# A change to a kernel

A Trainium2 kernel in Tile. Each change is traced through the code before it is run; then its result is given, and at the end why.

## The inputs

From the reference program:

~~~python
D_MODEL = 1024
BATCH = 1
SEQ = 512
DEPTH = 2
N_A_LAYERS = DEPTH // 2
N_B_LAYERS = DEPTH - N_A_LAYERS
N_DENSE_FFN = (DEPTH + 1) // 2
N_MOE_FFN = DEPTH // 2
S5_GROUP = 16
S5_GROUPS = D_MODEL // S5_GROUP
S5_STATE = 64
S5_DT_MIN = 1e-3
S5_DT_MAX = 1e-1
MLA_HEADS = 8
QK_NOPE = 128
QK_ROPE = 64
V_DIM = 128
Q_LORA = 256
KV_LORA = 128
ROPE_THETA = 10000.0
Q_BLOCK = 128
FFN_DIM = 2816
N_EXPERTS = 8
TOP_K = 2
EXPERT_DIM = 3584
ROUTE_BLOCK = 128
ALPHA = (2.0 * DEPTH) ** 0.25
BETA = (8.0 * DEPTH) ** -0.25
LN_EPS = 1e-5
RMS_EPS = 1e-6
kernel_name = 'yoco_s5_mla_moe_deepnorm'
~~~

The reference program's inputs, by name, type and shape:

~~~text
x: float32 [1, 512, 1024]
s5_lam_re: float32 [1, 64, 64]
s5_lam_im: float32 [1, 64, 64]
s5_log_step: float32 [1, 64]
s5_b_re: float32 [1, 64, 64, 16]
s5_b_im: float32 [1, 64, 64, 16]
s5_c_re: float32 [1, 64, 16, 64]
s5_c_im: float32 [1, 64, 16, 64]
s5_d: float32 [1, 1024]
s5_w_glu: float32 [1, 1024, 2048]
mla_q_w_a: float32 [1, 1024, 256]
mla_q_norm: float32 [1, 256]
mla_q_w_b: float32 [1, 256, 1536]
mla_o_w: float32 [1, 1024, 1024]
kv_w_a: float32 [1024, 192]
kv_norm: float32 [128]
kv_w_b: float32 [128, 2048]
ffn_w_in: float32 [1, 1024, 5632]
ffn_w_out: float32 [1, 2816, 1024]
moe_router: float32 [1, 1024, 8]
moe_w_in: float32 [1, 8, 1024, 7168]
moe_w_out: float32 [1, 8, 3584, 1024]
ln_g: float32 [2, 2, 1024]
ln_b: float32 [2, 2, 1024]
~~~

## The kernel

This version passes the check below. Parts that the changes do not touch are left out, as marked.

~~~python
import math
from contextlib import ExitStack
import concourse.bass as bass
import concourse.tile as tile
from concourse import mybir
F = mybir.dt.float32
R = mybir.dt.float32r
H = mybir.dt.float16
I32 = mybir.dt.int32
AF = mybir.ActivationFunctionType
OP = mybir.AluOpType
AX = mybir.AxisListType
D = 1024
KD = 8
SEQ = 512
TT = 4
G, NP, GC = 64, 64, 16
L = 8
NJ = SEQ // L
# ... lines 20 to 22 left out
NE = 8
# ... lines 24 to 39 left out
WS = 1024.0
XS = 16.0
HS = 16.0
GS = 16384.0
LNS = 608
# ... lines 45 to 51 stand in the diff
        self.t = [a, b]
    def __getitem__(self, key):
        k = key[1]
        if isinstance(k, slice):
            return self.t[k.start // 4][(key[0], slice(k.start % 4, k.start % 4 + k.stop - k.start)) + key[2:]]
        return self.t[k // 4][(key[0], k % 4) + key[2:]]
class Stream:
# ... lines 59 to 62 left out
    def load(self, upto, alloc=None):
        while self.loaded < min(upto, len(self.chunks)):
            i = self.loaded
            dst = alloc() if alloc else self.k.big.tile([128, 2048], F, name="raw", tag="r8", bufs=6)
            for ap, lo, hi, view in self.chunks[i]:
                d = dst[:, lo:hi]
                self.k.nc.sync.dma_start(view(d) if view else d, ap)
# ... lines 70 to 100 left out
class Kernel:
    def __init__(self, tc, A, out, dev=None):
        self.tc, self.nc, self.A, self.out = tc, tc.nc, A, out
        self.dev = dev or {}
        self.pools = []
        self.nps = 8
    def pool(self, name, side, **kw):
        p = self.tc.alloc_tile_pool(name=name, bufs=1, side=side, **kw)
        self.pools.append(p)
        return p
    def close(self):
        for p in reversed(self.pools):
            if not p._released:
                p.release()
# ... lines 115 to 130 left out
        self.before = p.tile([128, 128], H, name="before")
        nc.vector.tensor_scalar(self.before, jp, 0.0, None, op0=OP.is_gt)
# ... lines 133 to 157 left out
    def load_gb(self, layer, which, eng=None):
        g = self.gbp.tile([128, 2, D], F, name="gb", tag="gb", bufs=1)
        for i, n in enumerate(("ln_g", "ln_b")):
            src = self.A[n][layer, which]
            (eng or self.nc.gpsimd).dma_start(g[:, i], bass.AP(tensor=src.tensor, offset=src.offset, ap=[[0, 128], [1, D]]))
        self.gb = g
        self.junk = self.gbp.tile([128, D], mybir.dt.bfloat16, name="junk", tag="junk", bufs=1)
    def ln(self, x, sums, t=None, by=1.0):
        V = self.nc.vector
        m = self.ln_sq(x, sums)
        if t is not None:
# ... lines 169 to 171 left out
        if t is None:
            self.ln_norm([m], by)
        else:
            r, = self.rsqrt([m[2]], 1.0 / D, 1e-5 * by * by)
        yield
        if t is None:
# ... lines 178 to 181 left out
    def ln_sq(self, x, sums):
        nc = self.nc
        V = nc.vector
        nm = self.small([128, 1], "ln_nm")
        if sums.shape[1] == 2:
            V.tensor_scalar(nm, sums[:, 0:1], sums[:, 1:2], -1.0 / D, op0=OP.add, op1=OP.mult)
        else:
            V.tensor_reduce(nm, sums, axis=AX.X, op=OP.add)
            V.tensor_scalar(nm, nm, -1.0 / D, None, op0=OP.mult)
        ss = self.small([128, 1], "ln_ss")
        nc.scalar.activation(self.junk, x, AF.Square, bias=nm, accum_out=ss)
        return x, nm, ss
    def ln_norm(self, ms, by=1.0):
        nc = self.nc
        rs = self.rsqrt([ss for _, _, ss in ms], 1.0 / D, 1e-5 * by * by)
        nbs = [self.small([128, 1], "ln_nb") for _ in ms]
        for (x, nm, ss), r, nb in zip(ms, rs, nbs):
            nc.vector.tensor_mul(nb, nm, r)
        for (x, nm, ss), r, nb in zip(ms, rs, nbs):
            nc.scalar.activation(x, x, AF.Identity, scale=r, bias=nb)
    def ln_gb(self, x, cut=LNS):
        nc = self.nc
        g, b = self.gb[:x.shape[0], 0], self.gb[:x.shape[0], 1]
        for eng, c in ((nc.vector, slice(0, cut)), (nc.gpsimd, slice(cut, D)))[cut == 0:]:
            eng.tensor_mul(x[:, c], x[:, c], g[:, c])
            eng.tensor_add(x[:, c], x[:, c], b[:, c])
    def bank(self, name="ps"):
        return self.ps.tile([128, 512], F, name=name, tag="ps", bufs=self.nps)
    def transpose_tt(self, src, tt):
        nc = self.nc
        for hf in range(2):
            p = self.bank()
            for i in range(4):
                k = hf * 4 + i
                nc.tensor.transpose(p[:, i * 128:(i + 1) * 128], src[:, k * 128:(k + 1) * 128], self.ident)
# ... lines 217 to 222 left out
        for _ in range(n):
            self.nc.tensor.matmul(p, self.identr, self.identr[:, None].to_broadcast([128, 4, 128]), start=True, stop=True)
    def mm3(self, out, lh, ll, rh, rl, first, last, **kw):
        mm = self.nc.tensor.matmul
        mm(out, lh, rh, start=first, stop=False, **kw)
# ... lines 228 to 237 stand in the diff
            k = 2 * kp + j
            o = k % 4 * 512
            self.mm3(acc, self.xh[:, k, ts], self.xl[:, k, ts], w[0][:, o:o + 512], w[1][:, o:o + 512], k == 0, k == KD - 1)
    def glu_quarter(self, q, st, before=None):
        acc = [self.bank("glu") for _ in range(TT)]
        for kp in range(4):
            if kp % 2 == 0:
                w = st.get(2 * q + kp // 2, not before)
            if before:
                before(kp)
            for tt in range(TT):
                self.glu_mms(acc[tt], tt, kp, w)
                if kp == 3:
                    self.glu_evac(q, tt, acc[tt])
    def glu_last(self, st):
# ... lines 253 to 256 left out
        def mms(tt):
            acc[tt] = self.bank("glu")
            for kp in range(4):
                self.glu_mms(acc[tt], tt, kp, ws[kp // 2])
        def evac(tt):
            self.glu_evac(3, tt, acc.pop(tt))
            ln[tt] = self.ln(self.X[:, tt], self.lsum[:, tt],
                             room[:, tt % 2 * D:(tt % 2 + 1) * D] if tt in GLU_FAST else None)
# ... lines 265 to 276 left out
        do = {"M": mms, "E": evac, "s": lambda tt: next(ln[tt]), "T": lambda tt: self.transpose_tt(self.X[:, tt], tt),
              "c": conv, "a": half(0), "b": half(256)}
        for f, i in GLU_ORDER.split():
# ... lines 280 to 287 left out
    def ffn_chunks(self):
        w = self.A["ffn_w_in"][0].rearrange("(k p) (v f) -> p k v f", p=128, v=2)
        c = []
        for f in range(NF):
            c.append([(w[:, :, v, f * 128:(f + 1) * 128], v * 1024, (v + 1) * 1024,
                       lambda d: d.rearrange("p (k f) -> p k f", k=KD)) for v in range(2)])
        w = self.A["ffn_w_out"][0].rearrange("(f p) d -> p f d", p=128)
        for f in range(0, NF, 2):
            c.append([(w[:, f:f + 2], 0, 2048, lambda d: d.rearrange("p (f d) -> p f d", f=2))])
# ... lines 297 to 300 left out
    def ffn_f(self, f, w, t0, t1):
# ... lines 302 to 305 left out
        for v, p in enumerate((pg, pu)):
# ... lines 307 to 345 left out
    def out_mms(self, acc, a, tt, w, first, last):
        ts = slice(tt * 128, (tt + 1) * 128)
        for k in range(2):
            for hf in range(2):
                s = slice(k * D + hf * 512, k * D + (hf + 1) * 512)
                self.mm3(acc[hf], a[0][:, k, ts], a[1][:, k, ts], w[0][:, s], w[1][:, s], first and k == 0, last and k == 1)
    def residual(self, tt, acc, t=None):
        sums = self.small([128, 2], "res_s")
# ... lines 354 to 358 left out
    def mla_chunks(self):
# ... lines 360 to 362 left out
        for kk in range(2):
            c.append([(wk[:, 4 * kk:4 * kk + 4], 0, 768, lambda d: d.rearrange("p (k n) -> p k n", k=4)),
                      (wq[:, 4 * kk:4 * kk + 4], 768, 1792, lambda d: d.rearrange("p (k n) -> p k n", k=4))])
        wb = self.A["mla_q_w_b"][0].rearrange("(k p) (h n) -> p k h n", p=128, n=192)
        c.append([(wb[:, k, :, 128:192], k * 512, (k + 1) * 512, lambda d: d.rearrange("p (h n) -> p h n", n=64))
# ... lines 368 to 394 left out
    def mla_a(self, tt, wa):
# ... lines 396 to 414 left out
        k2 = kr[:, 0]
# ... lines 416 to 458 left out
    def mla_rope_t(self, tt):
        nc = self.nc
        ts = slice(tt * 128, (tt + 1) * 128)
        for hf in range(2):
            pt = self.ps.tile([128, 512], H, name="ps", tag="ps", bufs=8)
# ... lines 464 to 492 left out
    def mla_scores(self, h, qb, qk):
# ... lines 494 to 497 left out
        mm = nc.tensor.matmul
# ... lines 499 to 504 left out
    def mla_soft(self, qb, p):
        nc = self.nc
        n = (qb + 1) * 128
        nm = self.small([128, 1], "sm_m")
# ... lines 509 to 536 left out
    def mla_pv(self, h):
# ... lines 538 to 542 left out
        mm = nc.tensor.matmul
        mm(p, vh[:, 0, hs], ph[:, 0], start=True, stop=False)
        for kb in range(1, 4):
            s = slice(kb * 128, 512)
            self.mm3(p[:, s], vh[:, kb, hs], vl[:, kb, hs], ph[:, kb, s], pl[:, kb, s], False, False,
                     skip_group_check=True)
# ... lines 549 to 551 left out
    def mla(self, st):
# ... lines 553 to 613 left out
        pt = self.slot("pt", low=True)
        self.pt = [pt[:, :2048], pt[:, 2048:]]
# ... lines 616 to 621 left out
        part = {}
# ... lines 623 to 737 left out
    def route(self, lg):
# ... lines 739 to 748 left out
        s3 = [128, TT, NE]
# ... lines 750 to 774 left out
        pp = self.bank()
# ... lines 776 to 794 left out
        self.pr = p.tile([128, TT, NE], F, name="pr")
# ... lines 796 to 798 left out
        V.tensor_reduce(self.pr, t4, axis=AX.X, op=OP.add)
# ... lines 800 to 802 left out
        def late():
# ... lines 804 to 822 left out
            self.at = p.tile([128, 2 * NE], I32, name="at")
# ... lines 824 to 877 left out
    def where(self, r):
# ... lines 879 to 886 left out
        for s0 in range(0, cap, 128):
            n = min(128, cap - s0)
            ps = self.gbank()
# ... lines 890 to 915 left out
        for part, x in enumerate((self.xfh, self.xfl)):
# ... lines 917 to 990 left out
    def moe_out(self, i):
# ... lines 992 to 999 left out
        for ft in range(2):
# ... lines 1001 to 1007 left out
            for dt in range(KD):
                b, o = divmod(dt, 3)
                s = slice(ft * D + dt * 128, ft * D + (dt + 1) * 128)
                self.mm3(y[:, b, o * cap:(o + 1) * cap], woh[:, s], wol[:, s], hh, hl, first and o == 0, last,
                         skip_group_check=True)
# ... lines 1013 to 1037 left out
        for s0 in range(0, cap, 128):
# ... lines 1039 to 1050 left out
    def moe_sum(self):
# ... lines 1052 to 1062 left out
        sums, nm, ss, nb, sc = (self.hp.tile([128, TT], F, name="sum_" + n) for n in "abcde")
        self.sums = ss
# ... lines 1065 to 1090 left out
        for step in STEPS:
# ... lines 1092 to 1094 left out
    def moe(self, late):
# ... lines 1096 to 1103 left out
        for part in range(3):
# ... lines 1105 to 1115 left out
        at = [0] * len(PLAN)
        rows = []
# ... lines 1118 to 1135 left out
        for i in range(tot + 1):
# ... lines 1137 to 1153 left out
            if i > 0:
                self.moe_out(i - 1)
                r, c = MOE[i - 1]
                if c == NCH - 1 and r != LAST:
                    self.moe_y(r)
                    if r in self.ys:
                        rows.append(self.moe_rows(r))
                    if r == RANKS[0]:
                        rows += [self.where(q) for q in RANKS[1:]]
        for w in [rows] + work:
            for g in w:
                list(g)
    def finish(self):
# ... lines 1167 to 1174 left out
        sums = self.small([128, 2], "res_s")[:cap]
# ... lines 1176 to 1184 left out
        nc.gpsimd.indirect_dma_start(out=self.out.rearrange("b s d -> (b s) d"),
                                     out_offset=bass.IndirectOffsetOnAxis(ap=self.at[:cap, 2 * LAST:2 * LAST + 1], axis=0), in_=v, in_offset=None)
# ... lines 1187 to 1194 left out
        ps = self.gbank()
        nc.tensor.matmul(ps[:, :TT + 2], self.ones, bad, start=True, stop=True)
        nb = p.tile([128, 1], F, name="nb")
        V.tensor_reduce(nb, ps[:, :TT + 2], axis=AX.X, op=OP.add)
# ... lines 1199 to 1201 left out
    def general(self, flag):
        nc, tc, A = self.nc, self.tc, self.A
        V, mm = nc.vector, nc.tensor.matmul
        reg = nc.values_load(flag[0:1, 0:1], min_val=0, max_val=1,
                             skip_runtime_bounds_check_because="the result of a comparison")
        with tc.If(reg > 0):
            p = self.pool("general", "right")
            ps = self.pool("general_ps", None, space=bass.MemoryType.PSUM)
            X = self.X
            xt = p.tile([128, KD, 512], F, name="gxt")
            acc = p.tile([128, TT, D], F, name="gacc")
            self.gb = p.tile([128, 2, D], F, name="ggb")
            self.junk = p.tile([128, D], mybir.dt.bfloat16, name="gjunk")
            def bank():
                return ps.tile([128, 512], F, name="gp", tag="gp", bufs=8)
            def weights(src, c=slice(0, 512), t=None):
                t = p.tile([128, 512], F, name="gw0", tag="gw0", bufs=2) if t is None else t
                nc.sync.dma_start(t[:, c], src)
                return t
            def tile(name, *shape):
                return p.tile([128, *shape], F, name=name, tag=name, bufs=1)
            def tok(tt):
                return slice(tt * 128, (tt + 1) * 128)
            def flip(dst, src):
                for tt in range(TT):
                    for k in range(dst.shape[1]):
                        b = bank()
                        nc.tensor.transpose(b[:, :128], src[:, tt, tok(k)], self.ident)
                        V.tensor_copy(dst[:, k, tok(tt)], b[:, :128])
            def scaled(dst, src):
                for tt in range(TT):
                    V.tensor_scalar(dst[:, tt], src[:, tt], ALPHA, None, op0=OP.mult)
            def norm(rows, layer, which):
                for i, n in enumerate(("ln_g", "ln_b")):
                    src = A[n][layer, which]
                    nc.sync.dma_start(self.gb[:, i], bass.AP(tensor=src.tensor, offset=src.offset, ap=[[0, 128], [1, D]]))
                for tt in range(TT):
                    sums = self.small([128, 1], "fin_s")
                    V.tensor_reduce(sums, rows[:, tt], axis=AX.X, op=OP.add)
                    list(self.ln(rows[:, tt], sums))
            def gated(w_in, w_out, nf, gate):
                wi = w_in.rearrange("(k p) (v f) -> p k v f", p=128, v=2)
                wo = w_out.rearrange("(f p) d -> p f d", p=128)
                with tc.For_i(0, nf, 1) as f:
                    w = tile("gw", KD, 2, 128)
                    for v in range(2):
                        nc.sync.dma_start(w[:, :, v], wi[:, :, v, bass.ds(f * 128, 128)])
                    w2 = tile("gw2", D)
                    nc.sync.dma_start(w2, wo[:, bass.ds(f, 1)].rearrange("p o d -> p (o d)"))
                    b = [bank() for _ in range(2)]
                    for v in range(2):
                        for k in range(KD):
                            mm(b[v], w[:, k, v], xt[:, k], start=k == 0, stop=k == KD - 1)
# ... lines 1255 to 1257 left out
                    for tt in range(TT):
                        for hf in range(2):
                            y = bank()
                            mm(y, h[:, tok(tt)], w2[:, hf * 512:(hf + 1) * 512], start=True, stop=True)
                            a = acc[:, tt, hf * 512:(hf + 1) * 512]
                            if gate is None:
# ... lines 1264 to 1266 left out
            for dp in range(4):
                y = tile("gy", L, 2, 4, GC)
                nc.sync.dma_start(y.rearrange("p t i q c -> p (t i q c)"), self.YD[dp * 128:(dp + 1) * 128])
                for t0 in (0, 4):
                    b = bank()
                    for t in range(4):
                        nc.tensor.transpose(b[:, tok(t)], y[:, t0 + t].rearrange("j i q c -> j (i q c)"), self.ident)
# ... lines 1274 to 1285 stand in the diff
                    sg = tile("gh", 512)
                    nc.scalar.activation(sg, b[1][tt], AF.Sigmoid)
                    V.tensor_mul(sg, b[0][tt], sg)
                    V.scalar_tensor_tensor(X[:, tt, c], X[:, tt, c], ALPHA, sg, op0=OP.mult, op1=OP.add)
            norm(X, 0, 0)
            flip(xt, X)
# ... lines 1292 to 1298 left out
            for k in range(KD):
                w = weights(A["kv_w_a"][k * 128:(k + 1) * 128], slice(0, 192))
                weights(A["mla_q_w_a"][0, k * 128:(k + 1) * 128], slice(192, 448), w)
                for tt in range(TT):
                    mm(b[tt][:, :448], xt[:, k, tok(tt)], w[:, :448], start=k == 0, stop=k == KD - 1)
            gain = tile("ggain", 384)
            for n, c in (("kv_norm", slice(0, 128)), ("mla_q_norm", slice(128, 384))):
                src = A[n]
                nc.sync.dma_start(gain[:, c], bass.AP(tensor=src.tensor, offset=src.offset, ap=[[0, 128], [1, c.stop - c.start]]))
# ... lines 1308 to 1310 left out
            def rope(dst, src, tt):
                n = src.shape[1]
                t = tile("grope", 512)[:, :n * 64].rearrange("p (h v n) -> p h v n", h=n, v=2)
                for v in range(2):
                    V.tensor_mul(t[:, :, v], src[:, :, 1 - v], self.cs[:, tt, 1 + v, None].to_broadcast([128, n, 32]))
                    V.tensor_mul(dst[:, :, v], src[:, :, v], self.cs[:, tt, 0, None].to_broadcast([128, n, 32]))
# ... lines 1317 to 1337 left out
            for k in range(2):
                w = p.tile([128, 512], F, name="gw0", tag="gw0", bufs=2)
                nc.sync.dma_start(w.rearrange("p (h n) -> p h n", n=64), wb[:, k, :, 128:192])
                for tt in range(TT):
                    mm(b[tt], cT[:, k, tok(tt)], w, start=k == 0, stop=k == 1)
# ... lines 1343 to 1347 left out
            for h in range(HEADS):
                qT, kT, v = tile("gqt", 512), tile("gkt", 512), tile("gv", TT, 128)
                b = bank()
                for k in range(2):
                    mm(b, weights(wb[:, k, h, 0:128], slice(0, 128))[:, :128], cT[:, k], start=k == 0, stop=k == 1)
                nc.scalar.activation(qT, b, AF.Copy, scale=root)
                b = bank()
                mm(b, weights(wkv[:, h, 0], slice(0, 128))[:, :128], cT[:, 2], start=True, stop=True)
                V.tensor_copy(kT, b)
                w = weights(wkv[:, h, 1], slice(0, 128))
                for tt in range(TT):
                    b = bank()
                    mm(b[:, :128], cT[:, 2, tok(tt)], w[:, :128], start=True, stop=True)
# ... lines 1361 to 1364 left out
                for qb in range(TT):
                    n = (qb + 1) * 128
                    b = bank()
                    mm(b[:, :n], qT[:, tok(qb)], kT[:, :n], start=True, stop=False)
                    mm(b[:, :n], qrT[:, tok(qb)], krT[:, :n], start=False, stop=True)
# ... lines 1370 to 1372 left out
                    nm, s = self.small([128, 1], "gnm"), self.small([128, 1], "gsm")
                    V.tensor_reduce(nm, e[:, :n], axis=AX.X, op=OP.max, negate=True)
                    nc.scalar.activation(e[:, :n], e[:, :n], AF.Exp, bias=nm, accum_out=s)
# ... lines 1376 to 1383 left out
                    for kb in range(qb + 1):
                        mm(b[:, :128], v[:, kb], pT[:, kb], start=kb == 0, stop=kb == qb)
                    V.tensor_copy(xt[:, h, tok(qb)], b[:, :128])
            for c in (slice(0, 512), slice(512, 1024)):
                b = [bank() for _ in range(TT)]
                for k in range(KD):
                    w = weights(A["mla_o_w"][0, k * 128:(k + 1) * 128, c])
                    for tt in range(TT):
                        mm(b[tt], xt[:, k, tok(tt)], w, start=k == 0, stop=k == KD - 1)
# ... lines 1393 to 1400 left out
            for tt in range(TT):
                b = bank()
                for k in range(KD):
                    mm(b[:, :NE], xt[:, k, tok(tt)], wr[:, k], start=k == 0, stop=k == KD - 1)
# ... lines 1405 to 1407 left out
            s3 = [128, TT, NE]
            emb = em[:, None, :].to_broadcast(s3)
            m, ix, g = ([tile(f"g{n}{i}", TT) for i in range(2)] for n in ("m", "ix", "g"))
            for i in range(2):
                V.tensor_reduce(m[i], lt, axis=AX.X, op=OP.max)
                V.tensor_tensor(eq, lt, m[i][:, :, None].to_broadcast(s3), op=OP.is_equal)
                V.tensor_mul(eq, eq, emb)
                V.tensor_reduce(ix[i], eq, axis=AX.X, op=OP.min)
                if i == 0:
                    V.tensor_tensor(oh, emb, ix[0][:, :, None].to_broadcast(s3), op=OP.is_equal)
# ... lines 1418 to 1423 left out
            V.tensor_mul(G, oh, g[0][:, :, None].to_broadcast(s3))
            V.tensor_tensor(oh, emb, ix[1][:, :, None].to_broadcast(s3), op=OP.is_equal)
            V.tensor_mul(oh, oh, g[1][:, :, None].to_broadcast(s3))
# ... lines 1427 to 1433 left out
            ps.release()
            p.release()
    def s5_loads(self):
        nc = self.nc
        A = self.A
        p = self.r2
        self.b = p.tile([128, 2, 32, GC], F, name="b")
# ... lines 1441 to 1448 left out
        for i, n in enumerate(("s5_b_re", "s5_b_im")):
            nc.scalar.dma_start(self.b[:, i], A[n][0].rearrange("(g r) p c -> (r p) g c", r=2))
        self.bz = self.big.tile([128, 2 * 16 * 64 + GC], F, name="s5_bz", tag="r8", bufs=6)
# ... lines 1452 to 1454 left out
        for i, n in enumerate(("s5_c_re", "s5_c_im")):
            src = A[n][0].rearrange("g c p -> (g c) p").rearrange("(k q) p -> q k p", q=128)
            for r in range(2):
                nc.sync.dma_start(self.cin[:, i, :, r], src)
        x = A["x"][0].rearrange("(j t) d -> j t d", t=L)
        self.xj = []
        for q in range(2):
            t = self.wp.tile([128, 4096], F, name="xj", tag="wf", bufs=2)[:NJ].rearrange("j (t d) -> j t d", t=L)
            for c in (0, 256):
                nc.sync.dma_start(t[:, :, c:c + 256], x[:, :, q * 512 + c:q * 512 + c + 256])
            self.xj.append(t)
    def s5_tile(self, name, shape=(128, 32), dtype=F):
        return self.r2.tile(list(shape), dtype, name="s5_" + name)
    def s5_params(self):
        nc = self.nc
        V = nc.vector
        T = self.s5_tile
# ... lines 1472 to 1474 left out
        ps = self.bank()
        nc.tensor.transpose(ps[:, :96], self.prm_in, self.ident[:96, :96])
        prm = T("prm", (128, 3, 32))
        V.tensor_copy(prm, ps[:, :96].rearrange("p (a g) -> p a g", a=3))
        lr, li, ls = prm[:, 0], prm[:, 1], prm[:, 2]
        def expm1(x, nm):
            c, n, r, q, s, e = (T(nm + str(i)) for i in range(6))
# ... lines 1482 to 1495 left out
        th = T("th")
        V.tensor_mul(th, li, dt)
        k = T("k")
# ... lines 1499 to 1503 left out
        w = self.w = T("w", (128, 4, 32))
        sh = T("sh")
        nc.scalar.activation(w[:, 2], th, AF.Sin)
        nc.scalar.activation(sh, th, AF.Sin, scale=0.5)
        a = T("a")
        V.tensor_mul(a, lr, dt)
        em1, mag = expm1(a, "em")
        cm1 = T("cm1")
# ... lines 1512 to 1514 left out
        P = self.pw = self.r1.tile([128, 3, 4, 32], F, name="s5_pw")
        m1 = T("m1")
# ... lines 1517 to 1520 left out
        t = T("t", (128, 2, 32))
        den = T("den", (128, 2, 32))
# ... lines 1523 to 1525 left out
        f = T("f", (128, 4, 32))
# ... lines 1527 to 1535 left out
        V.tensor_scalar(f[:, 1], f[:, 2], -1.0, None, op0=OP.mult)
        for i in range(3):
            if i:
                re, im = P[:, i - 1, 0], P[:, i - 1, 2]
                V.tensor_mul(t[:, 0], re, re)
                V.tensor_mul(t[:, 1], im, im)
# ... lines 1542 to 1548 stand in the diff
    def s5_phases(self, mag):
        P = self.nc.gpsimd
        t = self.s5_tile("pt", (128, 2, 32))
        c = self.wp2 = self.s5_tile("wp", (128, 9, 4, 32))
        P.tensor_copy(c[:, 0, 0:3:2], self.w[:, 0:3:2])
        for i in range(9):
# ... lines 1555 to 1573 left out
    def s5_decay(self):
        self.dec = self.big.tile([128, 32, NJ], F, name="dec", tag="r8", bufs=6)
        self.nc.scalar.activation(self.dec, self.m8[:, :, None].to_broadcast([128, 32, NJ]), AF.Copy)
        self.nc.vector.memset(self.dec[:, :, 0:1], 0.0)
    def s5_e(self, eng, h):
        E = self.big.tile([128, 2, 16, NJ], F, name="s5_E", tag="r8", bufs=6)
        eng.memset(E[:, 0, :, 0:1], 1.0)
        eng.memset(E[:, 1, :, 0:1], 0.0)
        for i in range(6):
            n = 1 << i
            self.cmul(eng, E[:, :, :, n:2 * n], E[:, :, :, 0:n], self.wp2[:, 3 + i, :, h * 16:h * 16 + 16], 0, 16)
        return E
    def power(self, eng, i, h):
# ... lines 1587 to 1593 stand in the diff
        for g in range(g0, g1, step):
# ... lines 1595 to 1601 stand in the diff
            xs = x[:, :, s]
            eng.tensor_mul(t, self.swap(xs), ci[:, :, s, None].to_broadcast(sh))
            if n >= 64 and eng is self.nc.vector:
                for i in range(step):
                    eng.scalar_tensor_tensor(dst[:, :, g + i], x[:, :, g + i], one[:, 0, g + i:g + i + 1], t[:, :, i],
                                             op0=OP.mult, op1=OP.add)
                continue
            eng.tensor_mul(dst[:, :, s], xs, cr[:, :, s].to_broadcast(sh))
            eng.tensor_add(dst[:, :, s], dst[:, :, s], t)
    @staticmethod
    def swap(x):
        return bass.AP(tensor=x.tensor, offset=x.offset + x.ap[1][0], ap=[x.ap[0], [-x.ap[1][0], 2]] + list(x.ap[2:]))
    def s5_u(self):
        nc = self.nc
        xg = self.big.tile([128, 2048], F, name="s5_xg", tag="r8", bufs=6)[:NJ]
        xg = xg.rearrange("j (v g t c) -> j v g t c", v=2, t=L, c=GC)
        def copy(b):
            nc.scalar.activation(xg[:, b % 2], self.xj[b // 4][:, :, b % 4 * 128:(b % 4 + 1) * 128].rearrange(
                "j t (g c) -> j g t c", c=GC), AF.Copy)
# ... lines 1621 to 1624 left out
        for b in range(8):
# ... lines 1626 to 1631 left out
            nc.scalar.activation(self.U[:, b * 8:(b + 1) * 8], p.rearrange("p (g j) -> p g j", g=8), AF.Copy)
    def s5_a(self, eng, h):
        A = self.wp.tile([128, 2, 16, L * GC], F, name="s5_A", tag="wf", bufs=2)
        at = lambda t0, t1: A[:, :, :, t0 * GC:t1 * GC]
        hs = slice(h * 16, h * 16 + 16)
        pw = lambda i: self.power(eng, i, h)
        self.cmul(eng, at(7, 8), self.bb[:, :, hs], pw(0), 0, 16)
        self.cmul(eng, at(6, 7), at(7, 8), pw(0), 0, 16)
        self.cmul(eng, at(4, 6), at(6, 8), pw(1), 0, 16)
        self.cmul(eng, at(0, 4), at(4, 8), pw(2), 0, 16, one=self.pw[:, 2, :, hs])
        return A
    def s5_in(self, h, A, E):
        nc = self.nc
        V = nc.vector
        S = self.S
        V.memset(S[:, :, h * 16:h * 16 + 16, 0:1], 0.0)
# ... lines 1648 to 1657 left out
        for b in range(4):
            q = self.bank()
            for hh in range(2):
# ... lines 1661 to 1663 left out
                for i in range(2):
                    g = (h * 16 + b * 4 + hh * 2 + i) * 2
                    for part in range(2):
                        o = ((hh * 2 + i) * 2 + part) * 64
                        for par in range(2):
                            rows = slice(par * 64, par * 64 + 64)
                            nc.tensor.matmul(q[rows, o:o + 64], at[:, i, part, rows], self.U[:, g + par],
                                             start=True, stop=True)
            u = q.rearrange("p (g a j) -> p a g j", a=2, j=64)[:, :, :, 0:NJ - 1]
            s = S[:, :, h * 16 + b * 4:h * 16 + b * 4 + 4, 1:NJ]
            self.turn(s, u, E[:, :, b * 4:b * 4 + 4, 1:NJ], True)
# ... lines 1675 to 1682 stand in the diff
        for part in range(2):
            op = V.tensor_add if back == (part == 0) else V.tensor_sub
            op(dst[:, part], dst[:, part], t[:, part])
    def s5_scan(self, h, E):
        V = self.nc.vector
        hs = slice(h * 16, h * 16 + 16)
        dec = self.dec[:, hs].rearrange("p g j -> p (g j)")
        for part in range(2):
            s = self.S[:, part, hs].rearrange("p g j -> p (g j)")
            V.tensor_tensor_scan(s, dec, s, 0.0, op0=OP.mult, op1=OP.add)
        for b in range(4):
            s = self.S[:, :, h * 16 + b * 4:h * 16 + b * 4 + 4, 1:NJ]
            self.turn(s, s, E[:, :, b * 4:b * 4 + 4, 1:NJ], False)
    def s5_c(self):
        nc = self.nc
        for part in range(2):
            for hf in range(2):
# ... lines 1700 to 1704 left out
                for par in range(2):
                    rows = slice(par * 64, par * 64 + 64)
                    nc.scalar.activation(self.O[rows, part, hf * 16:hf * 16 + 16, 0:GC], pv[rows, :, par], AF.Copy,
                                         scale=-1.0 if part else 1.0)
    def s5_o(self, eng, h):
        hs = slice(h * 16, h * 16 + 16)
        ot = lambda l0, l1: self.O[:, :, hs, l0 * GC:l1 * GC]
        for i, n in enumerate((1, 2, 4)):
            self.cmul(eng, ot(n, 2 * n), ot(0, n), self.power(eng, i, h), 0, 16, conj=True, one=self.pw[:, i, :, hs])
    def s5_dd(self):
        V = self.nc.vector
        p = self.r2
        eye = p.tile([128, 2 * GC], F, name="s5_eye")
        V.tensor_reduce(eye, self.ident.rearrange("p (q c) -> p c q", q=4), axis=AX.X, op=OP.add)
        dr = p.tile([8, 2, 4, 2, GC], F, name="s5_dr")
        d4 = self.d8.rearrange("k (v q c) -> k v q c", v=2, c=GC)
        ps = self.bank()
        for v in range(2):
            V.tensor_copy(dr[:, v], d4[:, v, :, None].to_broadcast([8, 4, 2, GC]))
            self.nc.tensor.transpose(ps[:, v * 8:v * 8 + 8], dr[:, v].rearrange("k q s c -> k (q s c)"), self.ident[:8, :8])
        self.dd = self.r3.tile([128, 2, 8, 2 * GC], F, name="s5_dd")
        sh = [128, 2, 8, 2 * GC]
        dq = ps[:, :16].rearrange("p (v k) -> p v k", v=2)
        V.tensor_tensor(self.dd, dq[:, :, :, None].to_broadcast(sh), eye[:, None, None, :].to_broadcast(sh), op=OP.mult)
    def s5_bz(self, h):
        hs = slice(h * 16, h * 16 + 16)
        for par in range(2):
            rows = slice(par * 64, par * 64 + 64)
            self.nc.scalar.activation(self.bz[rows, GC:].rearrange("p (a g s c) -> p a g s c", a=2, s=4, c=GC)[:, :, :, 2 * par],
                                      self.bb[rows, :, hs], AF.Copy)
    def s5_t(self, h):
        self.T[h] = self.r1.tile([128, 32, 128], F, name="s5_T", tag="s5_T", bufs=1)
        return self.T[h]
    def s5_k(self, h):
        nc = self.nc
        mm = nc.tensor.matmul
        T = self.T[h]
        K = self.big.tile([128, 2, 4, 128], F, name="s5_K", tag="r8", bufs=6)
        for v in range(2):
            b = self.bank()
            for k in range(4):
# ... lines 1746 to 1748 left out
                O = [self.O[:, :, h * 16 + pr] for pr in prs]
                own, late = ([[self.bz[:, part * 1024 + pr * 64 + sh:part * 1024 + pr * 64 + sh + 64]
                               for part in range(2)] for pr in prs] for sh in (GC, 0))
                for w in range(2):
                    mm(o[w], own[w][0], O[w][:, 0], start=True, stop=False, tile_position=(0, w * 64))
                mm(b[:, k * 128:k * 128 + 2 * GC], self.ident, self.dd[:, v, h * 4 + k], start=False, stop=False,
                   skip_group_check=True)
                for part in range(2):
                    for w in range(2):
                        mm(o[w][:, GC:], late[w][part], O[w][:, part, :128 - GC], start=False, stop=False,
                           tile_position=(0, w * 64), skip_group_check=True)
                for w in range(2):
                    mm(o[w], own[w][1], O[w][:, 1], start=False, stop=True, tile_position=(0, w * 64))
            nc.scalar.activation(K[:, v], b.rearrange("p (k n) -> p k n", k=4), AF.Copy)
        for t in range(0, 128, 32):
            for w in range(4):
# ... lines 1765 to 1788 stand in the diff
        nc.gpsimd.dma_start(self.YD[dp * 128:(dp + 1) * 128], y.rearrange("p t i q c -> p (t i q c)"))
    def s5_xt(self, h):
        t = self.big.tile([128, 2, 4, 512], H, name="xt", tag="r8", bufs=6)
        self.xh.t[h], self.xl.t[h] = t[:, 0], t[:, 1]
    def s5_act(self, dp):
        nc = self.nc
        y = self.ydt.pop(dp)
        for t0 in (0, 4):
            p = self.bank()
            if dp % 2:
                pt = p.rearrange("p (r j t) -> p t r j", t=4, r=2)
                pv = p.rearrange("p (r j t) -> p r j t", t=4, r=2)
            else:
                pt = p.rearrange("p (t r j) -> p t r j", t=4, r=2)
                pv = p.rearrange("p (t r j) -> p r j t", t=4, r=2)
            for t in range(4):
                nc.tensor.transpose(pt[:, t], y[:, t0 + t].rearrange("j i q c -> j (i q c)"), self.ident)
            hi, lo = (x[:, 2 * dp:2 * dp + 2].rearrange("p r (j t) -> p r j t", t=L)[:, :, :, t0:t0 + 4]
                      for x in (self.xh, self.xl))
            nc.scalar.activation(hi, pv, AF.Copy)
            nc.vector.tensor_sub(lo, pv, hi)
    def run(self):
        nc, tc = self.nc, self.tc
        phases = self.dev.get("phases", "all")
        self.consts()
        dram = self.pool("scratch", None, space=bass.MemoryType.DRAM)
# ... lines 1815 to 1823 stand in the diff
        self.big = self.pool("big", "left")
        if phases != "moe":
            V = nc.vector
            self.r1 = self.pool("s5_1", "right")
            self.U = self.r1.tile([128, G, NJ], F, name="s5_U")
            self.S = self.r1.tile([128, 2, 32, NJ], F, name="s5_S")
            self.O = self.r1.tile([128, 2, 32, L * GC], F, name="s5_O")
            self.r3 = self.pool("s5_3", "right")
            self.r2 = self.pool("s5_2", "right")
            self.T, self.ydt = {}, {}
# ... lines 1834 to 1852 left out
            E.append(self.s5_e(nc.gpsimd, 1))
            self.s5_bz(1)
            self.r2.release()
# ... lines 1856 to 1859 left out
            self.s5_y(0)
            self.s5_o(V, 1)
            self.s5_y(1)
            self.T.clear()
# ... lines 1864 to 1867 left out
            del A1
            st.convert(1)
            self.s5_act(0)
            self.s5_act(1)
            self.s5_k(1)
# ... lines 1873 to 1880 stand in the diff
            self.r3.release()
            self.s5_xt(1)
            self.X = self.pool("x", "left").tile([128, TT, D], F, name="X")
            nc.sync.dma_start(self.X, self.A["x"][0].rearrange("(t p) d -> p t d", p=128))
            self.gbp = self.pool("gb", "left")
            self.tp = self.pool("glu_t", "left")
            self.lsum = self.small([128, TT, 4], "lsum", bufs=1)
# ... lines 1888 to 1897 stand in the diff
            self.r1.release()
            self.load_gb(0, 0, nc.sync)
            self.sl = self.pool("s8_low", "right")
            self.sp = self.pool("s8", "right")
            self.h = {}
            self.glu_quarter(1, st)
            def ahead(kp):
                if kp == 2:
# ... lines 1906 to 1916 left out
            self.sp.release()
        else:
            self.X = self.pool("x", "left").tile([128, TT, D], F, name="X")
# ... lines 1920 to 1932 left out
            self.sp.release()
# ... lines 1934 to 1936 left out
        keep, late = self.route(self.lg)
# ... lines 1938 to 1941 left out
        self.ps.release()
        self.hp = self.pool("moe_h", "right")
        self.pg = self.pool("psG", None, space=bass.MemoryType.PSUM)
        self.py = self.pool("psY", None, space=bass.MemoryType.PSUM)
# ... lines 1946 to 1948 left out
        self.moe(late)
        flag = self.finish()
        self.va = None
        self.hp.release()
        self.sl.release()
        self.op.release()
        self.xep.release()
        self.py.release()
        self.pg.release()
        self.wp.release()
        self.general(flag)
        self.close()
def body(tc, A, out, dev=None):
    with tc.manual_schedule():
        Kernel(tc, A, out, dev).run()
_INS = ['x', 's5_lam_re', 's5_lam_im', 's5_log_step', 's5_b_re', 's5_b_im', 's5_c_re', 's5_c_im',
        's5_d', 's5_w_glu', 'mla_q_w_a', 'mla_q_norm', 'mla_q_w_b', 'mla_o_w', 'kv_w_a', 'kv_norm', 'kv_w_b',
# ... lines 1966 to 1972 left out
def kernel(**inputs):
# ... lines 1974 to 1981 left out
    outs = [nc.dram_tensor(f"out_{i}_dram", s, mybir.dt.from_np(_np.dtype(d)), kind="ExternalOutput").ap()
            for i, (s, d) in enumerate(_OUTS)]
# ... lines 1984 to 1987 left out
~~~

## The check

Each version is built for the chip and then run in the instruction-level simulator with its race detector on. The run must end, and the outputs must be finite and agree with the reference within bounds. A version can fail by a data race, a semaphore race, a deadlock, NaN or inf, wrong values, a read of memory that it has not written, or a refusal by the build. The simulator fills memory that was never written with NaN and refuses most reads of bytes that still belong to an earlier tile. Tile gives a tile its slot at its first write; tiles of one tag take their slots in the order in which the code first writes them, while other ready work may be reordered; a deadlock over slots is found when the kernel is built.

## Change 1, to the kernel above

~~~diff
--- before.py
+++ after.py
@@ -45,7 +45,7 @@
 PS = 1024.0
 GLU_FAST = (2, 3)
 MLA_ORDER = "O0 R0 s0 s0 O1 R1 s1 s0 s1 O2 R2 s2 s1 s2 T0 O3 R3 s3 s2 s3 p0 T1 s3 g0 a0 T2 a1 A0 T3 a2 A1 r0 a3 q0 A2 r1 v0 q1 v1 t0 A3 r2 v2 t1 q2 r3 k0 v3 t2 q3 t3"
-GLU_ORDER = "M0 c2 E0 s0 M1 M2 E1 s1 s0 s1 s0 s1 T0 E2 s2 s2 T1 M3 E3 s2 s3 s3 s3 a0 T2 T3 a1 b0 c4 c3 b1"
+GLU_ORDER = "M0 c2 E0 s0 M1 M2 E1 s1 s0 s1 s0 s1 M3 T0 E2 s2 s2 T1 E3 s2 s3 s3 s3 a0 a1 T2 T3 b0 c4 c3 b1"
 RSQRT = 519526879.0
 class Halves:
     def __init__(self, a, b):
@@ -228,10 +228,15 @@
         mm(out, lh, rl, start=False, stop=False, **kw)
         mm(out, ll, rh, start=False, stop=last, **kw)
     def glu_chunks(self):
-        w = self.A["s5_w_glu"][0].rearrange("(k g r c) (v n) -> k r g c v n", k=4, r=2, c=GC, v=2)
-        return [[(w[kp, r, :, :, v, q * 256:(q + 1) * 256], o + v * 256, o + (v + 1) * 256, None)
-                 for kp in (k2, k2 + 1) for r in range(2) for v in range(2) for o in ((kp - k2) * 1024 + r * 512,)]
+        return [[(src, o + v * 256, o + (v + 1) * 256, view)
+                 for kp in (k2, k2 + 1) for r in range(2) for v in range(2) for o in ((kp - k2) * 1024 + r * 512,)
+                 for src, view in self.glu_rows(kp, r, v * D + q * 256, 256)]
                 for q in range(4) for k2 in (0, 2)]
+    def glu_rows(self, kp, r, c, n):
+        w = self.A["s5_w_glu"][0]
+        row = 2 * D
+        return [(bass.AP(tensor=w.tensor, offset=w.offset + (kp * 16 + i * 8 + (r ^ i)) * GC * row + c,
+                         ap=[[2 * GC * row, 4], [row, GC], [1, n]]), lambda d, i=i: d[i * 64:i * 64 + 64]) for i in range(2)]
     def glu_mms(self, acc, tt, kp, w):
         ts = slice(tt * 128, (tt + 1) * 128)
         for j in range(2):
@@ -1274,12 +1279,13 @@
                     V.tensor_copy(xt[:, 2 * dp:2 * dp + 2].rearrange("p r (j t) -> p r t j", t=L)[:, :, t0:t0 + 4],
                                   b.rearrange("p (t r j) -> p r t j", t=4, r=2))
             nc.sync.dma_start(X, A["x"][0].rearrange("(t p) d -> p t d", p=128))
-            wg = A["s5_w_glu"][0].rearrange("(k g r c) (v n) -> k r g c v n", k=4, r=2, c=GC, v=2)
             for c in (slice(0, 512), slice(512, 1024)):
                 b = [[bank() for _ in range(TT)] for _ in range(2)]
                 for k in range(KD):
                     for v in range(2):
-                        w = weights(wg[k // 2, k % 2, :, :, v, c])
+                        w = p.tile([128, 512], F, name="gw0", tag="gw0", bufs=2)
+                        for src, view in self.glu_rows(k // 2, k % 2, v * D + c.start, 512):
+                            nc.sync.dma_start(view(w), src)
                         for tt in range(TT):
                             mm(b[v][tt], xt[:, k, tok(tt)], w, start=k == 0, stop=k == KD - 1)
                 for tt in range(TT):
@@ -1542,7 +1548,7 @@
                 V.tensor_sub(P[:, i, 0], t[:, 0], t[:, 1])
                 V.scalar_tensor_tensor(P[:, i, 2], re, 2.0, im, op0=OP.mult, op1=OP.mult)
             V.tensor_scalar(P[:, i, 1::2], P[:, i, 2, None, :].to_broadcast([128, 2, 32]), -1.0, None, op0=OP.mult)
-        self.pwp = self.pt.tile([128, 3, 4, 32], F, name="s5_pwp")
+        self.pwp = self.pp.tile([128, 3, 4, 32], F, name="s5_pwp")
         nc.scalar.activation(self.pwp, P, AF.Copy)
         self.bb = self.r3.tile([128, 2, 32, GC], F, name="s5_bb")
         self.cmul(V, self.bb, self.b, f, 0, 32)
@@ -1587,7 +1593,7 @@
         return (self.pwp if eng is self.nc.vector else self.pw)[:, i, :, h * 16:h * 16 + 16]
     def cmul(self, eng, dst, x, cf, g0, g1, conj=False, one=None):
         n = x.shape[3]
-        step = min(g1 - g0, 512 // n)
+        step = min(g1 - g0, (256 if eng is self.nc.vector else 512) // n)
         cr = cf[:, 0, None, :, None]
         ci = cf[:, 2:4] if conj else cf[:, 1:3]
         nm = "s5_ctv" if eng is self.nc.vector else "s5_ctp"
@@ -1595,7 +1601,7 @@
             s = slice(g, g + step)
             sh = [128, 2, step, n]
             if eng is self.nc.vector:
-                t = self.pt.tile([128, 2, 512], F, name=nm, tag=nm, bufs=1)[:, :, :step * n]
+                t = self.pt.tile([128, 2, 256], F, name=nm, tag=nm, bufs=1)[:, :, :step * n]
             else:
                 t = self.r3.tile([128, 2, 512], F, name=nm, tag=nm, bufs=1)[:, :, :step * n]
             t = t.rearrange("p a (g n) -> p a g n", n=n)
@@ -1675,8 +1681,7 @@
     def turn(self, dst, x, E, back):
         V = self.nc.vector
         sh = list(x.shape)
-        t = self.pt.tile([128, 2, 512], F, name="s5_ctv", tag="s5_ctv", bufs=1).rearrange(
-            "p a (i n) -> p (a i n)", n=4 * NJ)[:, :8 * NJ]
+        t = self.pt.tile([128, 2, 256], F, name="s5_ctv", tag="s5_ctv", bufs=1).rearrange("p a n -> p (a n)")
         t = t.rearrange("p (a g n) -> p a g n", a=2, g=4)[:, :, :, :sh[3]]
         V.tensor_mul(t, self.swap(x), E[:, 1, None].to_broadcast(sh))
         V.tensor_mul(dst, x, E[:, 0, None].to_broadcast(sh))
@@ -1765,24 +1770,36 @@
                 (nc.gpsimd if h and w == 3 else nc.sync).dma_start(T[t:t + 32, w * 8:w * 8 + 8, t:],
                                   K[w * 32:w * 32 + 32, :, :, :128 - t].rearrange("p a b n -> p (a b) n"))
     def s5_y(self, dp):
-        nc = self.nc
-        mm = nc.tensor.matmul
-        y = self.r1.tile([128, L, 2, 4, GC], F, name="s5_y", tag="s5_y", bufs=2)
+        self.s5_ys(dp, self.s5_yt(dp))
+    def s5_yt(self, dp):
+        mm = self.nc.tensor.matmul
         T = self.T[dp // 2]
-        halves = [slice(par * 64, par * 64 + 64) for par in range(2)]
+        ps = []
         for i in range(2):
             dt = 2 * dp + i
             p = self.bank()
             for q in range(4):
-                pr = dt * 4 + q
-                c = slice(q * 128, (q + 1) * 128)
-                for par, rows in enumerate(halves):
-                    mm(p[rows, c], self.U[:, 2 * pr + par], T[:, (q % 2 * 2 + par) * 8 + q // 2 * 4 + dt % 4], start=True, stop=False,
-                       tile_position=(0, par * 64))
-                for part in range(2):
-                    for par, rows in enumerate(halves):
-                        mm(p[rows, c], self.S[rows, part, pr, 0:NJ], self.O[rows, part, pr], start=False,
-                           stop=part == 1, tile_position=(par * 64, par * 64))
+                for par in range(2):
+                    o = (par ^ i) * 64
+                    mm(p[o:o + 64, q * 128:(q + 1) * 128], self.U[:, 2 * (dt * 4 + q) + par],
+                       T[:, (q % 2 * 2 + par) * 8 + q // 2 * 4 + dt % 4], start=q == 0, stop=False,
+                       tile_position=(0, o), skip_group_check=True)
+            ps.append(p)
+        return ps
+    def s5_ys(self, dp, ps):
+        nc = self.nc
+        mm = nc.tensor.matmul
+        y = self.r1.tile([128, L, 2, 4, GC], F, name="s5_y", tag="s5_y", bufs=2)
+        for q in range(4):
+            for part in range(2):
+                for i, p in enumerate(ps):
+                    pr = (2 * dp + i) * 4 + q
+                    for par in range(2):
+                        rows = slice(par * 64, par * 64 + 64)
+                        o = (par ^ i) * 64
+                        mm(p[o:o + 64, q * 128:(q + 1) * 128], self.S[rows, part, pr, 0:NJ], self.O[rows, part, pr],
+                           start=False, stop=part == 1 and q == 3, tile_position=(par * 64, o), skip_group_check=True)
+        for i, p in enumerate(ps):
             nc.scalar.activation(y[:, :, i].rearrange("j t q c -> j q t c"),
                                  p.rearrange("j (q t c) -> j q t c", q=4, t=L), AF.Gelu_apprx_tanh)
         self.ydt[dp] = y
@@ -1815,9 +1832,8 @@
         self.XD = dram.tile([SEQ + 128, D], F, name="XD")
         self.YD = dram.tile([SEQ, D], F, name="YD")
         if phases != "moe":
-            self.ps = self.pool("psS", None, space=bass.MemoryType.PSUM)
-            self.nps = 5
-            self.pt = self.pool("psT", None, space=bass.MemoryType.PSUM)
+            self.pp, self.pt, self.ps = (self.pool("ps" + n, None, space=bass.MemoryType.PSUM) for n in "ptS")
+            self.nps = 6
         else:
             self.ps = self.pool("psA", None, space=bass.MemoryType.PSUM)
         self.wp = self.pool("w", "right")
@@ -1873,8 +1889,9 @@
             self.bz = None
             self.s5_scan(1, E[1])
             E = self.dec = None
-            self.pt.release()
-            self.ps.release()
+            self.pwp = None
+            for p in (self.ps, self.pt, self.pp):
+                p.release()
             self.nps = 8
             self.ps = self.pool("psA", None, space=bass.MemoryType.PSUM)
             st.load(2)
@@ -1888,10 +1905,11 @@
             def before(kp):
                 if kp == 2:
                     self.s5_y(2)
-                    self.s5_y(3)
+                    late = self.s5_yt(3)
                     self.s5_act(2)
+                    self.s5_ys(3, late)
+                if kp == 3:
                     self.s5_act(3)
-                if kp == 3:
                     st.convert(3)
             self.glu_quarter(0, st, before)
             self.T = None
~~~

### Trace

1. The hunks, in order.
- `GLU_ORDER`: M3 moves ahead of T0; a1 moves ahead of T2 and T3. Touches tag `ps`, `X`, `xh`/`xl`.
- `glu_chunks`/`glu_rows`: each weight DMA becomes two 64-partition DMAs with group index `r ^ i`.
- `general`: the same rows into `gw0`.
- `pwp` moves to a new PSUM pool `pp`.
- `cmul`, `turn`: `s5_ctv` shrinks to [128, 2, 256]; the VectorE step halves.
- `s5_y` splits into `s5_yt` and `s5_ys`; output quadrants become `(par ^ i) * 64`; `start=q == 0`.
- `run`: three PSUM pools, `nps = 6`; release order `ps`, `pt`, `pp`.
- `before`: `s5_yt(3)`, `s5_act(2)`, `s5_ys(3, late)`; `s5_act(3)` moves to kp 3.

2. PSUM space. `pwp` is 3·4·32·4 = 1536 bytes, one bank. `s5_ctv` is 2·256·4 = 2048 bytes, one bank. With 6 `ps` banks the sum is 8 × 2048 = 16384 bytes, the full partition. The old sum was 1 + 2 + 5 = 8. The pools are made as `pp`, `pt`, `ps` and released in reverse. `pwp` is written by `nc.scalar.activation(self.pwp, P, AF.Copy)` in fp32 before `power` reads it. It fits.

3. `cmul` and `turn`. For VectorE, n = 16 gives step 16, n = 32 gives 8, n = 64 gives 4; in `s5_e`, which runs on GpSimd, n = 1 to 32 gives at most step·n = 512. Every step divides 16 and 32. In `turn`, "(a n)" is 512 elements, split as 2 × 4 × 64, the same 8·NJ view as before. GpSimd keeps its SBUF tile. No slice overruns.

4. Does the weight permutation match the new y layout? Bank i, partitions o..o+63 (index j), columns (q, t, c) hold group 2(dt·4+q)+par with o = (par ^ i)·64. So y partition half r holds parity r ^ i. The transpose in `s5_act` gives partitions (i, q, c) and columns (r, j); `xh[:, 2dp + r]` at partition (i, q, c) is group 16dp + 8i + 2q + (r ^ i). `glu_rows` starts at group kp·16 + i·8 + (r ^ i), steps two groups four times, then 16 rows. kp 0, r 0: i = 0 gives groups 0, 2, 4, 6; i = 1 gives 9, 11, 13, 15. kp 3, r 0, i 1: 57 to 63, last row 1023. In `load`, `view(d)` takes `d[i*64:i*64+64]`, so both halves get written. `general` reads `YD` in the same layout. The layouts agree.

5. Accumulation flags. The Trainium skill, "PSUM — Partial Sum Buffer", states that a first matmul clears the written-bits of the whole bank on the quadrants it writes, and later matmuls overwrite where bits are clear. At q = 0, par 0 and par 1 each carry `start=True` on different quadrant pairs. q = 1 to 3 overwrite fresh columns. The `s5_ys` matmuls carry `start=False` and add. `tile_position=(0, o)` and `(par * 64, o)` match the operand start partitions. The sums are right if the writes are ordered.

6. Do two row tiles meet on one bank and quadrant? The same page warns that TensorE writes from different row tiles of one tiling mode into one bank × quadrant collide, and that different quadrants of a bank may be accessed together. In `s5_ys` the sequence per (q, part) is: bank 0 row 0 partitions 0–63; bank 0 row 64 partitions 64–127; bank 1 row 0 partitions 64–127; bank 1 row 64 partitions 0–63. In bank 0, partitions 0–63 see row tile 0 only; in bank 1, partitions 0–63 see row tile 64 only. Each bank × quadrant keeps one row tile through all 32 matmuls. The last `s5_yt` matmuls use all 128 rows, so they share array rows with the first `s5_ys` matmul on the same quadrant; the old code had that same succession, and here it spans a different tiling mode, which the warning does not cover. This remains the least settled access.

7. Slots in `before(2)`, with `nps = 8`. The four `acc` tiles are written at kp 0 and 1 and held to kp 3. `s5_y(2)` takes two banks, freed by its Gelu reads: 6 live. `s5_yt(3)` takes two: 8 at most. `s5_act(2)` needs two more, which wait for the Gelu reads of `s5_y(2)`; those depend only on earlier work, and the transposes need `y` from them anyway. `s5_ys(3)` allocates none. At kp 3, `s5_act(3)` takes two of the four freed banks. Tag `s5_y` (bufs 2): y2 and y3 are live, y0 and y1 were read earlier. `glu_mms` at kp 2 reads k = 4, 5, written by `s5_act(2)`; kp 3 reads k = 6, 7, written by `s5_act(3)` in `before(3)`, called ahead of the `tt` loop. No cycle and no early read.

8. M3 ahead of T0. `mms(3)` reads `xh[:, k, ts]` for tile 3, which only T3 rewrites, later in both orders. Banks: acc2 and acc3 live plus two for T0, within 8. The `s` counts are unchanged: three each for tiles 0, 1, 2 and 3. T0 follows the third s0, T1 the third s1, T2 and T3 their third steps. The move leaves the data intact.

9. a1 ahead of T2 and T3. Does it read tokens not yet transposed? `"a": half(0), "b": half(256)`, and `ffn_f(self, f, w, t0, t1)` takes a token range. The passing order runs a0 before T2 and T3 and b0 after them, which fits a = tokens 0–255 (T0, T1) and b = tokens 256–511. The index is then a weight or f index, and a1 needs T0 and T1, both earlier. The bodies of `half` and `conv` are left out (lines 265 to 276). Between the new and old places of a1 stand only T2 and T3, no `c` step, so its converted weights are the same. Its banks are requested before those of T2 and T3; all `acc` banks are evacuated by then, and b0, b1 keep their places.

10. Weighing. Space sums to exactly 8 banks, the slices fit, and the XOR in `glu_rows` matches the XOR in `s5_yt`/`s5_ys`. The slot count peaks at 8 with a release that does not depend on later work. No fault is certain. The possible ones, ranked: a PSUM conflict report on the interleaved `s5_ys` matmuls, then a slot cycle inside the left-out `half`. The riskiest new access is `mm(p[o:o + 64, ...], self.S[rows, ...])`, closed by `o = (par ^ i) * 64`, which ties each bank × quadrant to one row tile. The forecast is a pass.

Verdict before the run: it passes the check (chance of passing: 77 in 100).

### Result

The version passed the check. It also gave the right result on a Trainium2 chip.

## Why change 1 passed

A near version failed with a data race:

~~~text
PsumBankConflict: PSUM bank conflict (core 0): PE WRITE(ps_873) and the earlier PE WRITE(ps_873) both use PSUM bank 4, partitions 64-95, and nothing orders them: the earlier instruction is PE instruction #285 and engine PE is only synchronized with PE instructions through #267. PSUM collision: two Tensor Engine matmuls from different row tiles (stationary operands at SBUF partitions 64 and 0, tiling mode 64x64) write the same PSUM bank quadrant (partitions 64-127 and 64-127) without ordering. The PE array runs different row tiles of one tiling mode concurrently; on trn2 this is NRT error 1004 (PSUM_COLLISION) at 4 or more fp32 columns per matmul and silently wrong sums at 1-2 columns.
[cut]
~~~

From that version to this one (the hunks that bear on the fault; 2 others are left out):

~~~diff
--- before.py
+++ after.py
@@ -1780,9 +1776,10 @@
         T = self.T[dp // 2]
         ps = []
-        for dt in (2 * dp, 2 * dp + 1):
+        for i in range(2):
+            dt = 2 * dp + i
             p = self.bank()
             for q in range(4):
                 for par in range(2):
-                    o = (par ^ q % 2) * 64
+                    o = (par ^ i) * 64
                     mm(p[o:o + 64, q * 128:(q + 1) * 128], self.U[:, 2 * (dt * 4 + q) + par],
                        T[:, (q % 2 * 2 + par) * 8 + q // 2 * 4 + dt % 4], start=q == 0, stop=False,
@@ -1794,16 +1791,14 @@
         mm = nc.tensor.matmul
         y = self.r1.tile([128, L, 2, 4, GC], F, name="s5_y", tag="s5_y", bufs=2)
-        halves = [slice(par * 64, par * 64 + 64) for par in range(2)]
+        for q in range(4):
+            for part in range(2):
+                for i, p in enumerate(ps):
+                    pr = (2 * dp + i) * 4 + q
+                    for par in range(2):
+                        rows = slice(par * 64, par * 64 + 64)
+                        o = (par ^ i) * 64
+                        mm(p[o:o + 64, q * 128:(q + 1) * 128], self.S[rows, part, pr, 0:NJ], self.O[rows, part, pr],
+                           start=False, stop=part == 1 and q == 3, tile_position=(par * 64, o), skip_group_check=True)
         for i, p in enumerate(ps):
-            dt = 2 * dp + i
-            for q0 in (0, 2):
-                for part in range(2):
-                    for q in (q0, q0 + 1):
-                        pr = dt * 4 + q
-                        for par, rows in enumerate(halves):
-                            o = (par ^ q % 2) * 64
-                            mm(p[o:o + 64, q * 128:(q + 1) * 128], self.S[rows, part, pr, 0:NJ], self.O[rows, part, pr],
-                               start=False, stop=q0 == 2 and part == 1 and q == 3, tile_position=(par * 64, o),
-                               skip_group_check=True)
             nc.scalar.activation(y[:, :, i].rearrange("j t q c -> j q t c"),
                                  p.rearrange("j (q t c) -> j q t c", q=4, t=L), AF.Gelu_apprx_tanh)
~~~

The riskiest place is the `s5_ys` matmuls. They are 64x64 tiles whose stationary operand `self.S[rows, part, pr, 0:NJ]` starts at partition 0 or 64, and two banks are filled in alternation. The deciding rule is stated by the Trainium skill, "PSUM — Partial Sum Buffer", and repeated in the message: TensorE writes from different row tiles of one tiling mode into one bank × quadrant collide.

`o = (par ^ i) * 64` depends on `par` and the bank index `i`, not on `q` or `part`. In bank 0, partitions 0–63 receive row tile 0 only and partitions 64–127 row tile 64 only; in bank 1 the two are swapped. No quadrant changes row tile.

The near version had `o = (par ^ q % 2) * 64`, with `for q in (q0, q0 + 1)` inside one bank. There q = 0, par = 1 wrote partitions 64–127 from row tile 64, and the next matmul, q = 1, par = 0, wrote partitions 64–127 from row tile 0. That matches the message's "partitions 64 and 0" and "64-127 and 64-127", so this is likely the pair. The kernel before the change was protected by using the same `rows` for the output and for `self.S`, which `tile_position=(par * 64, par * 64)` restates.

The values hold because `(r ^ i)` in `glu_rows` undoes the same swap.

The trace in hindsight. Step 6 decided it, tying each bank × quadrant to one row tile; step 4 closed the values. Recounted: 1 + 1 + 6 = 8 banks; groups 0, 2, 4, 6 and 9, 11, 13, 15; 57 to 63, last row 1023; 32 matmuls in `s5_ys`; three `s` steps per tile. Step 9 rested on left-out lines, the bodies of `half` and `conv`, and inferred the token ranges; the pass bears it out. Step 6's doubt over the `s5_yt` to `s5_ys` succession across tiling modes drew no conflict report, and the chip run gave the right result. The slot count of step 7 built without a cycle.

To carry over. When a change moves the output partitions of row-tiled matmuls that share a PSUM bank, list for each bank × quadrant the start partitions of the stationary operands that write it; unordered writes of one tiling mode must come from one row tile. Then follow the new partition order through to the weight rows that contract with it.
